# A change to a kernel

A Trainium2 kernel in raw Bass. Each change is traced through the code before it is run; then its result is given, and at the end why.

## The inputs

From the reference program:

~~~python
D_MODEL = 1024
BATCH = 1
SEQ = 512
DEPTH = 2
HEAD_DIM = 64
H_A = D_MODEL // HEAD_DIM
KV_A = 4
G_A = H_A // KV_A
WINDOW_A = 128
BLOCK_A = 128
H_B = D_MODEL // HEAD_DIM
DILATED_GROUPS = ((128, 1), (512, 4), (2048, 16))
N_GROUPS_B = len(DILATED_GROUPS)
BLOCK_B = 64
D_FF = -(-8 * D_MODEL // (3 * 256)) * 256
RMS_EPS = 1e-6
NEG = -1e30
DEPTH_2 = 1
CTX_LEN = 256
GRID_W = 64
H_M = 8
D_HM = 64
W_M = H_M * D_HM
H_R = 8
D_HR = 64
W_R = H_R * D_HR
MIX_W = W_M + W_R
W_LORA = 64
A_LORA = 64
G_LORA = 128
CONV_K = 3
CONV_CH = 2 * W_M + 3 * W_R
SECTION_WIDTHS = (W_M, W_M, W_R, W_R, W_R, W_M, W_M, 4 * H_M, W_LORA, W_LORA, A_LORA, G_LORA)
IN_COLS = sum(SECTION_WIDTHS)
SPLIT_POINTS = tuple(int(v) for v in np.cumsum(SECTION_WIDTHS)[:-1])
CHUNK = 64
N_GROUPS = 4
E_PER_GROUP = 8
N_EXPERTS = N_GROUPS * E_PER_GROUP
TOP_K_IN_GROUP = 2
D_EXPERT = 512
MOE_BLOCK = 256
ALPHA = (2.0 * DEPTH_2) ** 0.25
BETA = (8.0 * DEPTH_2) ** -0.25
DECAY_SCALE = math.exp(-0.5)
def setup_inputs(seed=0):
    out = dict(first_inputs(seed))
    for name, value in second_inputs(seed + 1).items():
        if name != "x":
            out[name + "_2"] = value
    return out
def setup_inputs(seed=0):
    import zlib
    import numpy as np
    out = dict(_drawn_inputs(seed))
    spreads = {}
    factors = {'norm_mix': 3.337,
     'sink_a': 21.344,
     'ctx_2': 3.955,
     'c_ctx_2': 3.542,
     'm_bias_i_2': 14.157,
     'm_bias_f_2': 2.698,
     'm_norm_w_2': 4.641,
     'r_kk_2': 138.409,
     'r_ka_2': 3.158,
     'r_norm_w_2': 4.119,
     'r_norm_b_2': 19.394,
     'ln2_b_2': 2.823,
     'rt_g_b_2': 19.681,
     'rt_e_b_2': 14.563}
    for name, (base, spread) in spreads.items():
        noise = np.random.default_rng([zlib.crc32(name.encode()), seed]).standard_normal(out[name].shape)
        drawn = base * np.exp(spread * noise) if base else spread * noise
        out[name] = jnp.asarray(drawn.astype(out[name].dtype))
    for name, factor in factors.items():
        out[name] = (out[name] * factor).astype(out[name].dtype)
    return out
~~~

## The kernel

This version passes the check below. Parts that the changes do not touch are left out, as marked.

~~~python
from contextlib import ExitStack
import numpy as np
import concourse.bass as bass
from concourse import mybir
F32 = mybir.dt.float32
F32R = mybir.dt.float32r
U32 = mybir.dt.uint32
FLAG = mybir.dt.bfloat16
ALU = mybir.AluOpType
ACT = mybir.ActivationFunctionType
AX = mybir.AxisListType
P = 128
D = 1024
DC = D // P
# ... lines 15 to 34 left out
        self.ring, self.stream, self.loaded, self.used, self.units = ring, stream, loaded, used, units
        self.hi_ready, self.lo_ready = hi_ready, lo_ready
        self.at, self.split, self.whole_units = 0, 0, 0
# ... lines 38 to 41 left out
    def write_hi(self, act, j, i):
        n = self.at + i
        act.wait_ge(self.loaded[n % RING], 16 * (j + (n // RING + 1)))
        if n >= 2:
            act.wait_ge(self.used, j * RING + (n - 1))
        act.copy(self.hi[n % 2][:, :], self.ring[n % RING][:, :]).then_inc(self.hi_ready, 1)
# ... lines 48 to 52 left out
    def write_lo(self, pool, j, i):
        n = self.at + i
        pool.wait_ge(self.hi_ready, j * RING + (self.split_at(n) + 1))
        pool.tensor_tensor(self.lo[n % RING][:, :], self.ring[n % RING][:, :],
                           self.hi[n % 2][:, :].bitcast(F32), ALU.subtract).then_inc(self.lo_ready, 1)
    def split_at(self, n):
        return n - self.whole_units
    def end(self, units, ahead=0):
        self.at += units
        self.split = ahead
    def parts(self, pe, j, i):
        n = self.at + i
        pe.wait_ge(self.lo_ready, j * RING + (self.split_at(n) + 1))
        return self.hi[n % 2], self.lo[n % RING]
# ... lines 67 to 77 left out
        last = max(0, min(units - RING + ahead, self.units - RING - self.at))
# ... lines 79 to 91 left out
def over(eng, count, step, body, least=2):
# ... lines 93 to 99 left out
def product(pe, dst, a, b, start, stop):
    pe.matmul(dst, a[0], b[0], start=start, stop=False)
    pe.matmul(dst, a[0], b[1], start=False, stop=False)
    return pe.matmul(dst, a[1], b[0], start=False, stop=stop)
# ... lines 104 to 106 left out
    def semaphores(self, name, names):
        fresh = [self.nc.alloc_semaphore(f"{name}_{n}") for n in names]
        if self.retired:
            self.nc.clear_and_free_semaphores(self.retired)
        self.retired = fresh
        return fresh
class Normed:
    NAMES = ("h_hi_ready", "h_lo_ready", "summed", "mean_ready", "root_ready", "rstd_ready", "turned", "columns_ready")
# ... lines 115 to 174 left out
    NAMES = ("squared", "added_up")
# ... lines 176 to 316 left out
    NAMES = ("ctx_summed", "ctx_mean_ready", "ctx_centered", "ctx_squared", "ctx_square_summed", "ctx_var_ready", "ctx_root_ready",
             "ctx_rstd_ready", "ctx_scaled", "ctx_placed", "ctx_hi_ready", "ctx_lo_ready", "ctx_stored")
    def __init__(self, c, src, parts, rows, scale, shift, kept):
        self.c, self.src, self.parts, self.rows, self.scale, self.shift, self.kept = c, src, parts, rows, scale, shift, kept
# ... lines 321 to 374 left out
def out_stage(nc, c, w, o, parts, x, name, kept=None, context=None):
# ... lines 376 to 469 left out
        chunk_done, copied, v_done, v_copied, scale_loaded, constants_loaded = normed.use(fresh)
# ... lines 471 to 555 left out
    NAMES = ("cleared", "spread_ready", "pick_ready", "rows_turned", "strips_added", "mod_ready", "mod1_ready")
# ... lines 557 to 559 left out
        self.c, self.w, self.cond, self.bias, self.mod, self.mod1 = c, w, cond, bias, mod, mod1
# ... lines 561 to 564 left out
        self.cleared, self.spread_ready, self.pick_ready, self.rows_turned, self.strips_added, self.mod_ready, self.mod1_ready = semaphores
# ... lines 566 to 575 left out
        unit = self.w.arrived(pe, 0, n)
# ... lines 577 to 593 left out
    def finish(self, dve):
        dve.wait_ge(self.strips_added, 1)
        total = self.c.bank[7][:, 0:2 * self.n_out].rearrange("p (m s) -> p m s", s=2)
        dve.tensor_tensor(self.mod[:, :, :], total, self.bias.unsqueeze(2).broadcast_to([P, self.n_out, 2]), ALU.add).then_inc(self.mod_ready, 1)
        dve.wait_ge(self.mod_ready, 1)
        dve.tensor_scalar(self.mod1[:, :, :], self.mod[:, :, :], 1.0, None, ALU.add).then_inc(self.mod1_ready, 1)
# ... lines 600 to 603 left out
def attention_stage(nc, c, w, items, name, sink, project=None, modulation=None):
# ... lines 605 to 833 left out
    items = []
# ... lines 835 to 848 left out
    items = []
# ... lines 850 to 852 left out
        cols = [slice(h * DH, (h + 1) * DH) for h in heads]
# ... lines 854 to 867 left out
        self.c, self.h, self.qk, self.scale = c, h, qk, scale
    def bank_of(self, pair, j):
        return self.c.bank[7 if pair or j % 2 else 4][:, :]
    def copy(self, eng, w, pair, j, done, copied):
        n = pair * self.chunks + j
        if n % 2 == 0:
            eng.wait_ge(done, n // 2 + 1)
        else:
            eng.wait_ge(w.used, w.at + n // 2 + 1)
        src, dst, rstd = self.bank_of(pair, j), self.qk[pair % 2][:, j, :], self.c.rstd[:, :]
        if j != 1:
            src, rstd = (v.rearrange("p (i r) -> p r i", r=4) for v in (src, rstd))
            dst = dst.rearrange("p (r i) -> p r i", r=4)
        if j % 2 == 0:
            eng.scalar_tensor_tensor(out=dst, in0=src, scalar=self.scale[:, pair:pair + 1], in1=rstd, op0=ALU.mult, op1=ALU.mult).then_inc(copied, 1)
        else:
            eng.tensor_tensor(dst, src, rstd, ALU.mult).then_inc(copied, 1)
# ... lines 885 to 888 left out
        copied_act, copied_dve, dist_loaded, dist_ready, constants_loaded = normed.use(c.semaphores(
            "v_b", normed.names() + ("copied_act", "copied_dve", "dist_loaded", "dist_ready", "constants_loaded")))
# ... lines 891 to 955 left out
DM = 512
MC = DM // P
NH = 8
CTX = 256
TA = CTX + T
TAT = TA // P
GRID_W = 64
ROWS = T // GRID_W
CONV_CHUNKS = 5 * MC
# ... lines 965 to 969 left out
U_IN = 16
U_IN_COLUMNS = 14
# ... lines 972 to 978 left out
class Entry:
    NAMES = ("zeroed", "mean_ready", "floor_ready", "power_ready", "power_root_ready", "x_scale_ready", "centered", "squared", "square_summed",
             "var_ready", "var_root_ready", "scale_ready", "scaled", "placed", "h_hi_ready", "h_lo_ready", "x_ready", "loaded", "stored")
    def __init__(self, c, x, kept, h, room, gain, scale, shift, pads, loads):
        self.c, self.x, self.kept, self.h, self.scale, self.shift, self.pads, self.loads = c, x, kept, h, scale, shift, pads, loads
# ... lines 984 to 991 left out
        for to, of in self.loads:
# ... lines 993 to 996 left out
    def finish(self, sp):
        sp.wait_ge(self.loaded, 16 * len(self.loads))
        sp.wait_ge(self.stored, 16)
# ... lines 1000 to 1019 left out
    def vector(self, dve, w):
# ... lines 1021 to 1028 left out
        for grid, seq in self.pads:
# ... lines 1030 to 1033 left out
        dve.scalar_tensor_tensor(out=self.z_scale, in0=c.bank[4], scalar=1.0 / D, in1=self.floor, op0=ALU.mult, op1=ALU.add).then_inc(self.var_ready, 1)
# ... lines 1035 to 1039 left out
        def low(k):
            dve.wait_ge(self.h_hi_ready, k + 1)
            dve.tensor_tensor(self.h[1][k][:, CTX:TA], self.z[:, k, :], self.h[0][k][:, CTX:TA].bitcast(F32), ALU.subtract).then_inc(self.h_lo_ready, 1)
# ... lines 1043 to 1048 left out
        w.write_lo(dve, 0, 1)
        dve.wait_ge(self.power_root_ready, 1)
        dve.reciprocal(self.x_scale, self.x_scale).then_inc(self.x_scale_ready, 1)
        dve.wait_ge(self.x_scale_ready, 1)
# ... lines 1053 to 1061 stand in the diff
        ins.then_inc(sem, 1)
        count[0] += 1
        if wait:
            eng.wait_ge(sem, count[0])
        return count[0]
    return step
GATE_NAMES = ("dve_step", "neg_ready", "exp_ready", "ln_ready", "pre_ready", "post_ready", "turned", "cleared")
class Gates:
    def __init__(self, nc, u, g, at):
# ... lines 1071 to 1073 left out
        self.low, self.b, self.m, g.inter, self.reset = (buffer(n, i) for i, n in enumerate(("low", "bm", "m", "inter", "reset")))
        self.small = nc.alloc_sbuf_tensor_at("gates_small", [GR, 2, TAT], F32, offset=at + 4 * TA * 5)
# ... lines 1076 to 1121 stand in the diff
        act.activation(b, b, ACT.Exp).then_inc(self.exp_ready, 1)
        act.wait_ge(self.exp_ready, 1)
        act.activation(b, b, ACT.Ln, bias=1.0).then_inc(self.ln_ready, 1)
    def exponents(self, act):
        act.wait_ge(self.pre_ready, 1)
        for x in (self.g.inter, self.reset, self.m):
            act.activation(x[0:GR, :], x[0:GR, :], ACT.Exp).then_inc(self.post_ready, 1)
    def tensor(self, pe, c):
        pe.wait_ge(self.post_ready, 3)
        pe.wait_ge(self.pre_ready, 1)
        for n in range(3 * TAT):
            a, t = n // TAT, n % TAT
# ... lines 1134 to 1155 stand in the diff
        return c.wide[n % 4][:, 0:T]
    def con(n):
        return c.wide[n % 4][:, T:TA]
    with nc.Block() as block:
        @block.sync
        def _(sp):
# ... lines 1162 to 1165 left out
            sp.wait_ge(w.used, w.at + U_IN_COLUMNS)
            for to, of in constants:
                sp.dma_start(to, of).then_inc(constants_loaded, 16)
# ... lines 1169 to 1200 stand in the diff
                if k % 4 == 0:
                    unit = w.parts(pe, 0, U_IN_COLUMNS + k // 4)
# ... lines 1203 to 1205 left out
                if k % 4 == 3:
                    mm.then_inc(w.used, 1)
            gates.tensor(pe, c)
# ... lines 1209 to 1261 stand in the diff
                    col = COLS["conv"] + (3 * dy + dx) * CONV_CHUNKS + m
# ... lines 1263 to 1286 stand in the diff
    w.end(U_IN)
def gates_stage(nc, c, u, g, constants):
    cols_copied, spread, spread_copied, constants_loaded = c.semaphores("gates", ("cols_copied", "spread", "spread_copied", "constants_loaded"))
    with nc.Block() as block:
        @block.sync
        def _(sp):
            for to, of in constants:
                sp.dma_start(to, of).then_inc(constants_loaded, 16)
            sp.wait_ge(constants_loaded, 16 * len(constants))
        @block.tensor
        def _(pe):
            for d in range(2):
                for mm in range(MC):
# ... lines 1300 to 1303 left out
                    end = 0 if d else P - 1
# ... lines 1305 to 1317 left out
def mlstm_stage(nc, c, u, g, hsum):
    with ExitStack() as ctx:
# ... lines 1320 to 1324 left out
        small = sb("small", [P, 3, 2, 4])
# ... lines 1326 to 1496 left out
LEVELS = 7
def rwkv_prepare_stage(nc, c, u, r, f, rates_of, mask_loads, ident, begun):
    N = 2 * MC
    RB = 2
    with ExitStack() as ctx:
        def sb(n, shape):
            return ctx.enter_context(nc.sbuf_tensor(f"rp_{n}", shape, F32))
        sg, rates = sb("sg", [P, TAT, 2, DM]), sb("rates", [P, DM + 2 * (P + 2)])
        rn = u.key_norm
        lw = u.lw, nc.alloc_sbuf_tensor_at("rp_lw1", [P, TA], F32, offset=c.x_at + 4 * (RB * (TA + TAT * (P + 1)) + 4))
# ... lines 1507 to 1510 left out
        edges = nc.alloc_sbuf_tensor_at("rp_edges", [P, 2, 2, MC, TAT], F32, offset=small_at)
# ... lines 1512 to 1514 left out
        grown = early[:, 2 * TA + 2 * T:2 * TA + 2 * T + MC * TA].rearrange("p (m t) -> p m t", t=TA)
        heads = early[:, 2 * TA + 2 * T + MC * TA:2 * TA + 2 * T + MC * TA + MC * P].rearrange("p (m q) -> p m q", q=P)
# ... lines 1517 to 1527 stand in the diff
        weights1, since = rates[:, 0:DM], rates[:, DM:].rearrange("p (d t) -> p d t", d=2)
        own, other = (slice(1, P + 1), slice(0, P)), (slice(0, P), slice(1, P + 1))
        def tiles(x):
            return x.rearrange("p (j t) -> p j t", t=P)
# ... lines 1532 to 1535 left out
        with nc.Block() as block:
            @block.sync
            def _(sp):
                sp.dma_start(rates[:, :], rates_of).then_inc(rates_loaded, 16)
                for to, of in mask_loads:
                    sp.dma_start(to, of).then_inc(masks_loaded, 16)
                for i, (m, d) in enumerate(order):
                    sp.wait_ge(m_done, i + 1)
                    first = ORDER[d][0]
# ... lines 1545 to 1563 left out
            def _(pe):
                def z(n):
                    j, d = n // 2, n % 2
                    if n == 0:
                        pe.wait_ge(rates_loaded, 16)
                        pe.wait_ge(lw_ready, 3)
                    if n >= 4:
                        pe.wait_ge(sg_ready, n - 3)
                    pe.matmul(c.bank[n % 4][:, :], lw[d][:, j * P:(j + 1) * P], (lowrank[:, 0, :], weights1)[d], start=True, stop=True).then_inc(z_done, 1)
                def summed_up(i):
# ... lines 1574 to 1576 left out
                    else:
                        pe.wait_ge(exp_ready, i - 1)
                    for j in range(TAT):
                        mm = pe.matmul(sums(i)[:, j // 3, j % 3, :], sg[:, j, d, m * P:(m + 1) * P], since[:, d, :], start=True, stop=True)
                    mm.then_inc(summed, 1)
# ... lines 1582 to 1589 stand in the diff
                def spread_root(m):
                    pe.wait_ge(rn_ready, 1)
# ... lines 1592 to 1595 left out
                    pe.matmul(c.wide[3][:, T:TA], heads[:, m, :], rn[:, T:TA], start=True, stop=True).then_inc(spread, 1)
# ... lines 1597 to 1603 left out
                def gate(m):
                    if m < 2:
                        pe.wait_ge(a_ready, MC)
                    else:
                        pe.wait_ge(g_ready, m - 1)
                    pe.matmul(c.bank[4 + m % 2][:, :], lowrank[:, 2, m * P:(m + 1) * P], u.lg[:, :], start=True, stop=True).then_inc(g_done, 1)
# ... lines 1610 to 1660 left out
                def exponents(i):
                    m, d = order[i]
                    act.wait_ge(summed, i + 1)
                    if i >= RB:
                        act.wait_ge(m_done, i - RB + 1)
                    act.activation(halves(down[:, i % RB, :, own[d]]), sums(i)[:, :, :, 0:P], ACT.Exp, scale=-DECAY)
                    act.activation(halves(down[:, i % RB, :, P * d:P * d + 1]), sums(i)[:, :, :, P:P + 1], ACT.Exp, scale=DECAY)
                    act.copy(edges[:, d, :, m, :].rearrange("p e (h j) -> p e h j", h=2),
                             sums(i)[:, :, :, P:P + 2].rearrange("p h j e -> p e h j")).then_inc(edges_ready, 1)
                    act.activation(halves(tiles(up[:, i % RB, :])), sums(i)[:, :, :, 0:P], ACT.Exp, scale=DECAY).then_inc(exp_ready, 1)
                def gate(m):
                    act.wait_ge(g_done, m + 1)
                    act.copy(r.g[:, m, :], c.bank[4 + m % 2][:, :]).then_inc(g_ready, 1)
# ... lines 1674 to 1708 left out
            def _(dve):
# ... lines 1710 to 1729 left out
                def gain(d):
                    step(dve.tensor_tensor(f.gain[:, d, :, :], edges[:, d, 1, :, :], edges[:, d, 0, :, :], ALU.subtract))
                    pairs = list(zip(ORDER[d], ORDER[d][1:]))
                    for now, then in pairs:
                        add = dve.tensor_tensor(f.gain[:, d, :, now:now + 1], f.gain[:, d, :, now:now + 1], edges[:, d, 0, :, then:then + 1], ALU.add)
                        if (now, then) == pairs[-1]:
# ... lines 1736 to 1742 stand in the diff
                norm(0)
                norm(1)
# ... lines 1745 to 1755 left out
                for i, (m, d) in enumerate(order):
                    x = out[:, i % RB, :, :, :]
                    if i == N - 1:
                        dve.wait_ge(edges_ready, N - 1)
# ... lines 1760 to 1792 left out
        S, S2 = [sb(f"S{d}", [P, MC, DH]) for d in both], [sb(f"S2{d}", [P, MC, DH]) for d in both]
# ... lines 1794 to 1805 left out
        side = [c.bank[4:6], c.bank[6:8]]
# ... lines 1807 to 2205 left out
    NAMES = ("hn_heads_ready", "hn_summed", "hn_centered", "hn_squared", "hn_square_summed", "hn_var_ready", "hn_root_ready", "hn_rstd_ready",
             "hn_gain_ready", "hn_spread", "hn_shift_ready", "hn_scaled", "hn_gained", "hn_mixed_ready", "x_back")
# ... lines 2208 to 2272 left out
    NAMES = ("norm_step", "measured", "root_ready")
    def __init__(self, sb, steps):
        self.parts, self.stats, self.rstd, self.eps = sb("norm_parts", [P, 2, 6]), sb("norm_stats", [P, steps, 2]), sb("norm_rstd", [P, steps]), sb("norm_eps", [P, 1])
# ... lines 2276 to 2278 left out
    def begin(self, dve):
        self.step = chain_of(dve, self.norm_step)
        self.step(dve.memset(self.eps[:, :], LN_EPS))
    def vector(self, dve, n, src, mid, dst, scale, shift):
        for i in range(2):
            self.step(dve.bn_stats(self.parts[:, i, :], src[:, i * T:(i + 1) * T]), i == 1)
        dve.bn_aggr(self.stats[:, n, :], self.parts[:, :, :].rearrange("p i s -> p (i s)")).then_inc(self.measured, 1)
        dve.wait_ge(self.measured, n + 1)
        dve.scalar_tensor_tensor(out=mid, in0=src, scalar=self.stats[:, n, 0:1], in1=scale, op0=ALU.subtract, op1=ALU.mult)
        dve.wait_ge(self.root_ready, n + 1)
        self.step(dve.reciprocal(self.rstd[:, n:n + 1], self.rstd[:, n:n + 1]))
        return dve.scalar_tensor_tensor(out=dst, in0=mid, scalar=self.rstd[:, n:n + 1], in1=shift, op0=ALU.mult, op1=ALU.add)
# ... lines 2291 to 2303 left out
        eg, sums, group = sb("eg", [P, TT, E_GROUPS]), sb("sums", [P, TT, 8]), sb("group", [P, TT])
# ... lines 2305 to 2307 left out
        turn_of, low, high = sb("turn_of", [P, 2, TT]), sb("low", [P, 2, TT]), sb("high", [P, 2, TT])
# ... lines 2309 to 2311 left out
        sb("pad", [P, (wide_at - nc.sbuf_base) // 4])
# ... lines 2313 to 2327 left out
        before, total = counts[:, 0:TT * EXPERTS], counts[:, TT * EXPERTS:]
# ... lines 2329 to 2610 left out
        gate, scale, shift = self.rows
# ... lines 2612 to 2629 left out
        def finish(t):
            y = self.both[t][:, 1, :]
            dve.wait_ge(self.mean_ready, t + 1)
            dve.scalar_tensor_tensor(out=y, in0=self.x[:, t, :], scalar=self.neg[:, t:t + 1], in1=scale, op0=ALU.add, op1=ALU.mult).then_inc(self.finished, 1)
            dve.wait_ge(self.root_ready, t + 1)
            dve.reciprocal(self.rstd[:, t:t + 1], self.rstd[:, t:t + 1]).then_inc(self.finished, 1)
            dve.wait_ge(self.finished, 2 * t + 2)
            for cols in [slice(0, D)] if t < TT - 1 else [slice(0, T), slice(T, D)]:
                dve.scalar_tensor_tensor(out=y[:, cols], in0=y[:, cols], scalar=self.rstd[:, t:t + 1], in1=shift[:, cols],
                                         op0=ALU.mult, op1=ALU.add).then_inc(self.placed, 1)
# ... lines 2640 to 2650 left out
    def at(n, place, shape, dt=F32):
# ... lines 2652 to 2662 left out
    blank, held, begun = sb("blank", [P, 1]), sb("held", [P, 2]), sb("begun", [P, 2])
# ... lines 2664 to 2726 left out
            def step(e, j2, s):
                if 1 <= s <= EXPERTS - AHEAD:
                    pool.wait_ge(x_turned, e + s)
                    take_rows(e, j2, s + AHEAD - 1, 2 * e + 2 * s + AHEAD - 2)
                if s >= 1:
                    g = s - 1
                    pool.wait_ge(low_read, e + (g + 2))
                    pool.wait_ge(high_read, e + (g + 2))
                    indices(give[g % 2][:, :], route.slots[:, 1, bass.ds(TT * j2 + r + TT * g, 1)],
                            2 * e + min(2 * s + AHEAD - 1, EXPERTS + s - 1))
                    pool.indirect_dma_start(pair_rows, bass.IndirectOffsetOnAxis(give[g % 2][:, 0:1], 0), results[:, g % 2, :], None,
                                            bounds_check=last_pair, oob_is_err=False).then_inc(scattered[g % 2], 16)
# ... lines 2739 to 2866 left out
    e.hi, e.lo, e.rounds_ready, e.slots_ready = hi, lo, rounds_ready, slots_ready
# ... lines 2868 to 2878 left out
def second_block(nc, c, w, a, x, mod, mod1, mod_rows, ctx_parts, out, upto, dump):
    with ExitStack() as block_ctx:
        def sb(n, shape, dt=F32):
            return block_ctx.enter_context(nc.sbuf_tensor(n, shape, dt))
# ... lines 2883 to 2890 left out
        def at(part, which=0, plus=False):
            return lambda k: (mod1 if plus else mod)[:, part * DC + k, which:which + 1]
        with ExitStack() as mixer_ctx:
            def sm(n, shape, dt=F32):
                return mixer_ctx.enter_context(nc.sbuf_tensor(n, shape, dt))
# ... lines 2896 to 2903 left out
            hsum, mixed = view(0, TT, DM), view(0, DC, T)
# ... lines 2905 to 2907 left out
            f.stored, f.first_here = [[nc.alloc_semaphore(f"factors_{n}{d}") for d in range(2)] for n in ("stored", "first")]
            f.first = [late[:, 2048:4096].rearrange("p (m a t) -> p m a t", m=MC, a=4)]
            f.scratch = nc.dram_tensor("factors", [2, TAT, P, MC, 4, P], F32, kind="Internal").ap()
            with ExitStack() as in_ctx:
                def si(n, shape, dt=F32):
                    return in_ctx.enter_context(nc.sbuf_tensor(n, shape, dt))
                conv_at = -(-nc.sbuf_base // 32) * 32
                u.conv = si("conv", [P, CONV_CHUNKS, TA])
# ... lines 2916 to 2922 stand in the diff
                    raw = smm("gate_raw", [P, 2 * TA])
                    at_v1 = -(-nc.sbuf_base // 32) * 32
# ... lines 2925 to 2927 left out
                    with ExitStack() as p_ctx:
                        def sp_(n, shape, dt=F32):
                            return p_ctx.enter_context(nc.sbuf_tensor(n, shape, dt))
                        sp_("after_v1", [P, 2 * UNIT - TAT * NH * (DH + 1)])
                        room = u.conv[:, :, :].rearrange("p m t -> p (m t)")
                        kept = nc.dram_tensor("x_mixing", [P, DC, T], F32, kind="Internal").ap()
# ... lines 2934 to 2940 left out
                        entry = Entry(c, x, kept, h_parts, room[:, 5632:5632 + (DC + 6) * T].rearrange("p (k t) -> p k t", t=T),
                                      COLS["norm_final"], at(1, 0, True), at(0, 0), pads, loads)
                        gates = Gates(nc, u, g, c.x_at)
                        u.pair = nc.alloc_sbuf_tensor_at("pair_rows", [P, 8, P], F32, offset=c.ring_at + 4 * 16 * P)
                        u.never = nc.alloc_sbuf_tensor_at("never", [P, 2, P], F32, offset=c.ring_at + 4 * 24 * P)
                        r.lowrank = nc.alloc_sbuf_tensor_at("lowrank", [P, 3, DM], F32, offset=c.ring_at + 4 * 2 * TAT * 4 * P)
# ... lines 2947 to 2961 left out
                masks, wide = Bag(), 2 * 4 * P + 2 * (LEVELS - 1) * DH + DH
# ... lines 2963 to 2994 left out
COLS = {}
def columns(names):
    at = 0
    for n, wide in names:
        COLS[n] = at
# ... lines 3000 to 3008 left out
        w.hi = [first.enter_context(nc.sbuf_tensor(f"unit_hi{i}", [P, UNIT], F32R)) for i in range(2)]
# ... lines 3010 to 3023 left out
            parts = [layer.enter_context(nc.sbuf_tensor(f"ctx_{n}", [P, DC, CTX], F32R)) for n in ("hi", "lo")]
# ... lines 3025 to 3051 left out
def program(nc, a, out, upto=99, dump=None):
    with ExitStack() as ctx:
# ... lines 3054 to 3056 left out
        ring, lo = [], []
# ... lines 3058 to 3062 left out
        c.wide = [ctx.enter_context(nc.psum_tensor(f"wide{i}", [P, 1024], F32)) for i in range(4)]
# ... lines 3064 to 3066 left out
        c.cols = sb("cols", [P, N_COLS])
# ... lines 3068 to 3071 left out
                    nc.alloc_semaphore("used"), nc.alloc_semaphore("unit_hi_ready"), nc.alloc_semaphore("unit_lo_ready"), units)
        w.lo = lo
# ... lines 3074 to 3094 left out
def by_column_chunk(wt):
    return unitize(blocks(wt).reshape(-1, P, P))
# ... lines 3097 to 3102 left out
def first_block_units(i):
# ... lines 3104 to 3117 left out
    for m in range(DC):
        cols = slice(m * P, (m + 1) * P)
        yield by_column_chunk(np.concatenate([b[:, g, s, cols] for g in range(3) for s in range(2)], 1))
# ... lines 3121 to 3134 stand in the diff
        if s < EXPERTS:
            yield by_row_chunk(i["ex_gate_2"][0, s])
            yield by_row_chunk(i["ex_up_2"][0, s])
# ... lines 3138 to 3155 left out
def mixer_constants():
# ... lines 3157 to 3162 left out
    before = [i[:, None] < i[None, :], i[:, None] > i[None, :]]
# ... lines 3164 to 3171 left out
    for k in range(LEVELS - 1):
        in_block = i[:, None] >> (k + 1) == i[None, :] >> (k + 1)
        high, low = i[:, None] >> k & 1, i[None, :] >> k & 1
# ... lines 3175 to 3183 left out
def arrays_of(i):
    i = {k: np.asarray(v) for k, v in i.items()}
    dist_a, dist_b = distances()
    q_scale_a, q_scale_b = query_scales()
# ... lines 3188 to 3199 stand in the diff
    weights1[DH:], weights1[0] = i["r_wB_2"][0].reshape(P, DM)[DH:], i["r_w0_2"][0].reshape(2, DM)[1]
    return {
        "weights": np.concatenate([*first_block_units(i), *second_block_units(i)]),
# ... lines 3203 to 3231 left out
~~~

## The check

Each version is built for the chip and then run in the instruction-level simulator with its race detector on. The run must end, and the outputs must be finite and agree with the reference within bounds. A version can fail by a data race, a semaphore race, a deadlock, NaN or inf, wrong values, a read of memory that it has not written, or a refusal by the build. The simulator fills memory that was never written with NaN and refuses most reads of bytes that still belong to an earlier tile. The race detector takes semaphore waits and drains, with what follows from them, as order. Queue order serves between TensorE's matmuls and transposes, except in the row-tile case below; on another engine it does not order a compute instruction's write after an earlier compute instruction's read, whatever the distance. It also counts as data races, when nothing orders them, two engines on one PSUM bank and 32-partition quadrant, reads included; two matmuls from different row tiles of one tiling mode into one bank and quadrant; and two Pool instructions in which different Q7 cores both read or both write the same 16 partitions, the cores being counted from each operand's start partition. A wait on an engine's compute instruction covers its earlier compute instructions. Most reads of SBUF or PSUM bytes last written under another tensor's name are refused, padding included.

## Change 1, to the kernel above

~~~diff
--- before.py
+++ after.py
@@ -1053,9 +1053,11 @@
         for k in range(DC):
             dve.scalar_tensor_tensor(out=self.x[:, k, :], in0=self.x[:, k, :], scalar=self.gain(k), in1=self.x_scale, op0=ALU.mult,
                                      op1=ALU.mult).then_inc(self.x_ready, 1)
+        w.write_lo(dve, 0, 2)
 ORDER = ([0, 1, 2, 3, 4, 5], [1, 0, 5, 4, 3, 2])
 SIDE = (0, 32)
 GR = 40
+GATES_AT = 1
 def chain_of(eng, sem):
     count = [0]
     def step(ins, wait=True):
@@ -1076,46 +1078,61 @@
         g.bm, g.rows = self.b, (self.low, self.reset, self.m)
     def use(self, semaphores):
         (self.dve_step, self.neg_ready, self.exp_ready, self.ln_ready, self.pre_ready, self.post_ready, self.turned, self.cleared) = semaphores
-    def vector(self, dve):
-        R = slice(0, GR)
-        u, g, small = self.u, self.g, self.small
-        low, m, b, reset = (x[R, :] for x in (self.low, self.m, self.b, self.reset))
+    def gpsimd(self, pool):
+        g = self.g
+        pool.memset(g.bm[:, :], 0.0).then_inc(self.cleared, 1)
+        pool.memset(g.inter[:, :], 0.0).then_inc(self.cleared, 1)
+        pool.memset(self.reset[0:GR, :], 1.0).then_inc(self.cleared, 1)
+        pool.memset(self.small[:, :, :], 0.0).then_inc(self.cleared, 1)
+        pool.wait_ge(self.cleared, 4)
+        pool.memset(self.reset[0:32, 0:TA:P], 0.0).then_inc(self.cleared, 1)
+        pool.memset(self.reset[32:GR, P - 1:TA:P], 0.0).then_inc(self.cleared, 1)
+    def of(self, x):
+        return x[0:GR, :]
+    def begin(self, dve):
+        self.step = chain_of(dve, self.dve_step)
+        low, b, lf = self.of(self.low), self.of(self.b), self.u.lf[0:GR, :]
+        dve.wait_ge(self.cleared, 6)
+        self.step(dve.tensor_scalar(low, lf, 0.0, None, ALU.min))
+        dve.scalar_tensor_tensor(out=b, in0=low, scalar=2.0, in1=lf, op0=ALU.mult, op1=ALU.subtract).then_inc(self.neg_ready, 1)
+    def rates(self, dve):
+        low = self.of(self.low)
+        dve.wait_ge(self.ln_ready, 1)
+        self.step(dve.tensor_tensor(low, low, self.of(self.b), ALU.subtract))
+    def scan_forward(self, dve):
+        side = slice(0, 32)
+        self.step(dve.tensor_tensor_scan(self.m[side, :], self.low[side, :], self.u.li[side, :], 0.0, ALU.add, ALU.max), False)
+        self.step(dve.tensor_tensor_scan(self.b[side, :], self.reset[side, :], self.low[side, :], 0.0, ALU.mult, ALU.add), False)
+    def scan_backward(self, dve):
+        side = slice(32, GR)
+        for lo, hi, init in ((0, CTX, 0.0), (CTX, TA, self.m[side, 0:1])):
+            def back(x):
+                return x[side, lo:hi][:, ::-1]
+            self.step(dve.tensor_tensor_scan(back(self.b), back(self.reset), back(self.low), 0.0, ALU.mult, ALU.add), False)
+            self.step(dve.tensor_tensor_scan(back(self.m), back(self.low), back(self.u.li), init, ALU.add, ALU.max))
+    def edges(self, dve):
+        low, b, m = (self.of(x) for x in (self.low, self.b, self.m))
+        small, ends = self.small, (slice(P - 1, TA, P), slice(0, TA, P))
+        self.step(dve.tensor_tensor(low, self.u.li[0:GR, :], b, ALU.subtract), False)
+        for d in range(2):
+            side = slice(SIDE[d], SIDE[d] + NH)
+            last = self.m[side, ends[d]]
+            self.step(dve.tensor_copy(small[side, 1, :], self.b[side, ends[d]]), False)
+            if d == 0:
+                self.step(dve.tensor_copy(small[side, 0, 1:TAT], last[:, 0:TAT - 1]), False)
+            else:
+                self.step(dve.tensor_copy(small[side, 0, 2:TAT - 1], last[:, 3:TAT]), False)
+                self.step(dve.tensor_copy(small[side, 0, 0:1], last[:, 1:2]), False)
+                self.step(dve.tensor_copy(small[side, 0, TAT - 1:TAT], last[:, 0:1]))
+        self.step(dve.tensor_tensor(b, b, m, ALU.subtract))
+    def finish(self, dve):
+        g, small = self.g, self.small
         def tiles(x):
-            return x.rearrange("p (j t) -> p j t", t=P)
-        step = chain_of(dve, self.dve_step)
-        dve.memset(g.bm[:, :], 0.0).then_inc(self.cleared, 1)
-        dve.memset(g.inter[:, :], 0.0).then_inc(self.cleared, 1)
-        dve.wait_ge(self.cleared, 2)
-        step(dve.memset(reset, 1.0))
-        step(dve.memset(self.reset[0:32, 0:TA:P], 0.0))
-        step(dve.memset(self.reset[32:GR, P - 1:TA:P], 0.0))
-        step(dve.tensor_scalar(low, u.lf[R, :], 0.0, None, ALU.min))
-        dve.scalar_tensor_tensor(out=b, in0=low, scalar=2.0, in1=u.lf[R, :], op0=ALU.mult, op1=ALU.subtract).then_inc(self.neg_ready, 1)
-        dve.wait_ge(self.ln_ready, 1)
-        step(dve.tensor_tensor(low, low, b, ALU.subtract))
-        for side, rev in ((slice(0, 32), False), (slice(32, GR), True)):
-            if not rev:
-                step(dve.tensor_tensor_scan(self.m[side, :], self.low[side, :], u.li[side, :], 0.0, ALU.add, ALU.max))
-                step(dve.tensor_tensor_scan(self.b[side, :], self.reset[side, :], self.low[side, :], 0.0, ALU.mult, ALU.add))
-            else:
-                for lo, hi, init in ((0, CTX, 0.0), (CTX, TA, self.m[side, 0:1])):
-                    def back(x):
-                        return x[side, lo:hi][:, ::-1]
-                    step(dve.tensor_tensor_scan(back(self.m), back(self.low), back(u.li), init, ALU.add, ALU.max))
-                    step(dve.tensor_tensor_scan(back(self.b), back(self.reset), back(self.low), 0.0, ALU.mult, ALU.add))
-        step(dve.tensor_tensor(low, u.li[R, :], b, ALU.subtract))
-        step(dve.tensor_tensor(b, b, m, ALU.subtract))
-        step(dve.memset(small[:, :, :], 0.0))
-        for d in range(2):
-            side = slice(SIDE[d], SIDE[d] + 8)
-            end = 0 if d else P - 1
-            step(dve.tensor_copy(small[side, 1, :], g.bm[side, end:TA:P]))
-            for before, tile in zip(ORDER[d], ORDER[d][1:]):
-                at = before * P + end
-                step(dve.tensor_copy(small[side, 0, tile:tile + 1], self.m[side, at:at + 1]))
-        step(dve.tensor_tensor(tiles(g.inter[R, :]), tiles(b), small[:, 0, :].unsqueeze(2).broadcast_to([GR, TAT, P]), ALU.add))
-        step(dve.tensor_tensor(tiles(reset), tiles(low), small[:, 1, :].unsqueeze(2).broadcast_to([GR, TAT, P]), ALU.add))
-        dve.tensor_scalar(m, m, -1.0, None, ALU.mult).then_inc(self.pre_ready, 1)
+            return x[0:GR, :].rearrange("p (j t) -> p j t", t=P)
+        self.step(dve.tensor_tensor(tiles(g.inter), tiles(self.b), small[:, 0, :].unsqueeze(2).broadcast_to([GR, TAT, P]), ALU.add), False)
+        self.step(dve.tensor_tensor(tiles(self.reset), tiles(self.low), small[:, 1, :].unsqueeze(2).broadcast_to([GR, TAT, P]), ALU.add), False)
+        self.step(dve.tensor_scalar(self.of(self.m), self.of(self.m), -1.0, None, ALU.mult))
+        dve.tensor_copy(small[0:1, 0, 0:1], small[0:1, 0, 0:1]).then_inc(self.pre_ready, 1)
     def logarithm(self, act):
         b = self.b[0:GR, :]
         act.wait_ge(self.neg_ready, 1)
@@ -1134,22 +1151,22 @@
             pe.matmul(c.bank[6 + n // 9][:, n % 9 * GR:(n % 9 + 1) * GR], self.g.rows[a][0:GR, t * P:(t + 1) * P],
                       c.ident[0:GR, 0:GR], start=True, stop=True).then_inc(self.turned, 1)
 def project_in_stage(nc, c, w, h, u, pads, entry, gates, constants):
-    items = [("conv", m) for m in range(CONV_CHUNKS)] + [("lw", 0), ("la", 0), ("lg", 0), ("li", 0), ("lf", 0)]
-    items += [("mo", m) for m in range(MC)]
-    chunk_of = []
-    for kind, m in items:
-        chunk_of.append(chunk_of[-1] + (kind != "lf") if chunk_of else 0)
-    chunk_done, copied, convolved, v_copied_act, v_copied_dve, silu_done, ones_written, constants_loaded, *rest = c.semaphores(
+    items = [("mixed", 0), ("lw", 0), ("lg", 0)] + [("mo", m) for m in range(MC)] + [("conv", m) for m in range(CONV_CHUNKS)]
+    CONV_FIRST = len(items) - CONV_CHUNKS
+    chunk_done, copied, convolved, v_copied_act, v_copied_dve, silu_done, ones_written, constants_loaded, blank, *rest = c.semaphores(
         "proj_in", ("chunk_done", "copied", "convolved", "v_copied_act", "v_copied_dve", "silu_done", "ones_written",
-                    "constants_loaded") + Entry.NAMES + GATE_NAMES)
+                    "constants_loaded", "blank") + Entry.NAMES + GATE_NAMES)
     entry.use(rest[:len(Entry.NAMES)])
     gates.use(rest[len(Entry.NAMES):])
-    ends = [i + 1 == len(items) or chunk_of[i + 1] != chunk_of[i] for i in range(len(items))]
-    ends = [e and chunk_of[i] % 2 == 1 for i, e in enumerate(ends)]
-    CONV, U_CONV = 12, CONV_CHUNKS // 2
+    ends = [n % 2 == 1 or n + 1 == len(items) for n in range(len(items))]
+    def latent_only(m):
+        return m // MC in (0, 2)
+    taps = [8 if latent_only(m) else 10 for m in range(CONV_CHUNKS)]
+    def convolved_by(m):
+        return sum(taps[:m + 1])
     def complete(eng, n):
         if ends[n]:
-            eng.wait_ge(w.used, w.at + chunk_of[n] // 2 + 1)
+            eng.wait_ge(w.used, w.at + n // 2 + 1)
         else:
             eng.wait_ge(chunk_done, sum(not e for e in ends[:n + 1]))
     def lat(n):
@@ -1169,32 +1186,31 @@
             sp.wait_ge(constants_loaded, 16 * len(constants))
         @block.gpsimd
         def _(pool):
-            pool.wait_ge(w.lo_ready, w.split_at(w.at + U_CONV + 1))
-            for n in range(U_CONV + 1, U_IN):
-                w.write_lo(pool, 0, n)
+            for part in (u.li, u.lf):
+                pool.memset(part[:, :], 0.0).then_inc(blank, 1)
+            pool.wait_ge(entry.stored, 16)
+            gates.gpsimd(pool)
             pool.wait_ge(w.used, w.at + U_IN)
             pool.memset(u.v1[:, :, :, DH:DH + 1], 1.0).then_inc(ones_written, 1)
         @block.tensor
         def _(pe):
             entry.tensor(pe)
             for n, (kind, m) in enumerate(items):
-                q = chunk_of[n]
-                if kind != "lf" and q % 2 == 0:
-                    unit = w.parts(pe, 0, q // 2)
+                if n % 2 == 0:
+                    unit = w.parts(pe, 0, n // 2)
                 if n >= 4:
                     pe.wait_ge(copied, n - 3)
-                first = P // 2 if kind == "lf" else 0
-                wide = P // 2 if kind in ("la", "li", "lf") else P
-                parts = [(lat(n), slice(CTX, TA))] + ([(con(n), slice(0, CTX))] if kind not in ("mo", "lg") else [])
+                parts = [(lat(n), slice(CTX, TA))]
+                if kind in ("mixed", "lw") or kind == "conv" and not latent_only(m):
+                    parts.append((con(n), slice(0, CTX)))
                 for dst, toks in parts:
                     if n == 0 and toks.start == 0:
                         pe.wait_ge(entry.loaded, 16 * len(entry.loads))
                     for k in range(DC):
                         if n == 0 and toks.start == CTX:
                             pe.wait_ge(entry.h_lo_ready, k + 1)
-                        b = (q % 2 * DC + k) * P + first
-                        mm = product(pe, dst[0:wide, :], [part[:, b:b + wide] for part in unit], [part[k][:, toks] for part in h],
-                                     k == 0, k == DC - 1)
+                        b = (n % 2 * DC + k) * P
+                        mm = product(pe, dst, [part[:, b:b + P] for part in unit], [part[k][:, toks] for part in h], k == 0, k == DC - 1)
                 mm.then_inc(w.used if ends[n] else chunk_done, 1)
             pe.wait_ge(copied, len(items))
             for k in range(DC):
@@ -1209,53 +1225,70 @@
         @block.scalar
         def _(act):
             def silu(m):
-                act.wait_ge(convolved, CONV * (m + 1))
-                act.activation(u.conv[:, m, :], u.conv[:, m, :], ACT.Silu).then_inc(silu_done, 1)
+                act.wait_ge(convolved, convolved_by(m))
+                at = CTX if latent_only(m) else 0
+                act.activation(u.conv[:, m, at:TA], u.conv[:, m, at:TA], ACT.Silu).then_inc(silu_done, 1)
             w.write_hi(act, 0, 0)
             entry.scalar(act, lambda: w.write_hi(act, 0, 1))
             act.wait_ge(entry.zeroed, 4)
             act.wait_ge(entry.loaded, 16 * len(entry.loads))
             for n, (kind, m) in enumerate(items):
                 complete(act, n)
-                if n >= 1 and ends[n - 1] and chunk_of[n] // 2 + 1 < U_IN:
-                    w.write_hi(act, 0, chunk_of[n] // 2 + 1)
+                if n >= 2 and n % 2 == 0:
+                    w.write_hi(act, 0, n // 2 + 1)
                 if kind == "conv":
                     grid, seq = pads[m % 2]
                     if m >= 2:
-                        act.wait_ge(convolved, CONV * (m - 1))
-                    act.copy(seq[:, 1:CTX + 1], con(n))
-                    act.copy(grid[:, 1:ROWS + 1, 1:GRID_W + 1], lat(n).rearrange("p (r x) -> p r x", x=GRID_W)).then_inc(copied, 1)
+                        act.wait_ge(convolved, convolved_by(m - 2))
+                    if m == 0:
+                        act.wait_ge(entry.x_ready, DC)
+                    middle = c.cols[:, COLS["conv"] + 4 * CONV_CHUNKS + m:COLS["conv"] + 4 * CONV_CHUNKS + m + 1]
+                    if not latent_only(m):
+                        act.copy(seq[:, 1:CTX + 1], con(n))
+                        act.activation(u.conv[:, m, 0:CTX], con(n), ACT.Copy, scale=middle)
+                    act.copy(grid[:, 1:ROWS + 1, 1:GRID_W + 1], lat(n).rearrange("p (r x) -> p r x", x=GRID_W))
+                    act.activation(u.conv[:, m, CTX:TA], lat(n), ACT.Copy, scale=middle).then_inc(copied, 1)
                     if 3 <= m < 3 + 2 * MC:
                         silu(m - 3)
+                    if m == GATES_AT + 1:
+                        gates.logarithm(act)
+                    if m == GATES_AT + 9:
+                        gates.exponents(act)
                 elif kind == "lw":
                     act.activation(u.lw[:, CTX:TA], lat(n), ACT.Tanh)
                     act.activation(u.lw[:, 0:CTX], con(n), ACT.Tanh).then_inc(copied, 1)
-                elif kind == "la":
-                    act.copy(u.la[0:64, CTX:TA], lat(n)[0:64, :])
-                    act.copy(u.la[0:64, 0:CTX], con(n)[0:64, :]).then_inc(copied, 1)
+                elif kind == "mixed":
+                    act.copy(u.la[:, CTX:TA], lat(n))
+                    act.copy(u.la[:, 0:CTX], con(n))
+                    act.wait_ge(blank, 2)
+                    for dst, at in ((u.li, 0), (u.lf, 64)):
+                        for side in SIDE:
+                            to, of = slice(side, side + NH), slice(at + side, at + side + NH)
+                            act.activation(dst[to, CTX:TA], lat(n)[of, :], ACT.Identity, bias=u.bias[of, :])
+                            last = act.activation(dst[to, 0:CTX], con(n)[of, :], ACT.Identity, bias=u.bias[of, :])
+                    last.then_inc(copied, 1)
                 elif kind == "lg":
                     act.activation(u.lg[:, :], lat(n), ACT.Sigmoid).then_inc(copied, 1)
-                elif kind in ("li", "lf"):
-                    dst, b = (u.li, u.bias[0:64, 0:1]) if kind == "li" else (u.lf, u.bias[0:64, 1:2])
-                    act.activation(dst[:, CTX:TA], lat(n)[0:64, :], ACT.Identity, bias=b)
-                    act.activation(dst[:, 0:CTX], con(n)[0:64, :], ACT.Identity, bias=b).then_inc(copied, 1)
                 else:
                     act.activation(u.mo[:, m, :], lat(n), ACT.Sigmoid).then_inc(copied, 1)
             w.write_hi(act, 0, U_IN - 1)
-            gates.logarithm(act)
-            gates.exponents(act)
             act.wait_ge(w.used, w.at + U_IN)
             for t in range(3):
                 act.copy(u.v1[:, t, :, 0:DH], c.bank[t].rearrange("p (h e) -> p h e", e=DH)).then_inc(v_copied_act, 1)
         @block.vector
         def _(dve):
             entry.vector(dve, w)
+            w.write_lo(dve, 0, 3)
             for m in range(CONV_CHUNKS):
                 grid, seq = pads[m % 2]
-                if m >= 2 and m % 2 == 0:
-                    w.write_lo(dve, 0, m // 2 + 1)
-                dve.wait_ge(copied, m + 1)
-                at = CONV * m
+                if m == 0:
+                    w.write_lo(dve, 0, 4)
+                elif m % 2 == 1:
+                    w.write_lo(dve, 0, (m + 9) // 2)
+                elif m == CONV_CHUNKS - 2:
+                    w.write_lo(dve, 0, U_IN_COLUMNS)
+                dve.wait_ge(copied, CONV_FIRST + m + 1)
+                at, step = convolved_by(m - 1), 0
                 go = u.conv[:, m, CTX:TA].rearrange("p (r x) -> p r x", x=GRID_W)
                 so = u.conv[:, m, 0:CTX]
                 def weight(dy, dx):
@@ -1263,24 +1296,35 @@
                     return c.cols[:, col:col + 1]
                 def shifted(dy, dx):
                     return grid[:, dy:dy + ROWS, dx:dx + GRID_W]
-                dve.tensor_scalar(go, shifted(0, 0), weight(0, 0), None, ALU.mult).then_inc(convolved, 1)
-                dve.tensor_scalar(so, seq[:, 0:CTX], weight(1, 0), None, ALU.mult).then_inc(convolved, 1)
-                step = 2
-                for tap in range(1, 9):
+                for n, tap in enumerate((0, 1, 2, 3, 5, 6, 7, 8)):
                     dy, dx = tap // 3, tap % 3
-                    dve.wait_ge(convolved, at + step - (1 if tap <= 3 else 0))
+                    paired = not latent_only(m)
+                    if n >= 1:
+                        dve.wait_ge(convolved, at + step - (1 if paired and n <= 2 else 0))
                     dve.scalar_tensor_tensor(out=go, in0=shifted(dy, dx), scalar=weight(dy, dx), in1=go,
                                              op0=ALU.mult, op1=ALU.add).then_inc(convolved, 1)
                     step += 1
-                    if tap <= 2:
-                        dve.wait_ge(convolved, at + step - 1)
-                        dve.scalar_tensor_tensor(out=so, in0=seq[:, tap:tap + CTX], scalar=weight(1, tap), in1=so,
+                    if paired and n < 2:
+                        if n == 1:
+                            dve.wait_ge(convolved, at + step - 1)
+                        dve.scalar_tensor_tensor(out=so, in0=seq[:, 2 * n:2 * n + CTX], scalar=weight(1, 2 * n), in1=so,
                                                  op0=ALU.mult, op1=ALU.add).then_inc(convolved, 1)
                         step += 1
-                assert step == CONV
-            dve.wait_ge(copied, items.index(("lf", 0)) + 1)
-            dve.wait_ge(entry.stored, 16)
-            gates.vector(dve)
+                assert step == taps[m]
+                if m == GATES_AT:
+                    dve.wait_ge(copied, 1)
+                    gates.begin(dve)
+                if m == GATES_AT + 3:
+                    gates.rates(dve)
+                if m == GATES_AT + 4:
+                    gates.scan_forward(dve)
+                if m == GATES_AT + 5:
+                    gates.scan_backward(dve)
+                if m == GATES_AT + 6:
+                    gates.edges(dve)
+                if m == GATES_AT + 7:
+                    gates.finish(dve)
+            w.write_lo(dve, 0, U_IN - 1)
             dve.wait_ge(w.used, w.at + U_IN)
             for t in range(3, TAT):
                 dve.tensor_copy(u.v1[:, t, :, 0:DH], c.bank[t].rearrange("p (h e) -> p h e", e=DH)).then_inc(v_copied_dve, 1)
@@ -1517,11 +1561,11 @@
         lowrank = r.lowrank
         (z_done, sg_ready, kap_ready, a_done, a_ready, grown_ready, rn_ready, heads_ready,
          spread, kh_ready, kmod_ready, rk_ready, minus_ready, bonus_done, bonus_ready, g_done, g_ready, turned, v_copied, rates_loaded, summed,
-         edges_ready, exp_ready, m_done, masks_loaded, one_ka_ready, gain_step, edge_ready, gain_ready, padded, lw_ready) = c.semaphores("rp", (
+         edges_ready, exp_ready, m_done, masks_loaded, one_ka_ready, gain_step, edge_ready, gain_ready, lw_ready) = c.semaphores("rp", (
              "z_done", "sg_ready", "kap_ready", "a_done", "a_ready", "grown_ready",
              "rn_ready", "heads_ready", "spread", "kh_ready", "kmod_ready", "rk_ready", "minus_ready", "bonus_done", "bonus_ready", "g_done",
              "g_ready", "turned", "v_copied", "rates_loaded", "summed", "edges_ready", "exp_ready", "m_done",
-             "masks_loaded", "one_ka_ready", "gain_step", "edge_ready", "gain_ready", "padded", "lw_ready"))
+             "masks_loaded", "one_ka_ready", "gain_step", "edge_ready", "gain_ready", "lw_ready"))
         col = lambda name, m: c.cols[:, COLS[name] + m:COLS[name] + m + 1]
         rr, kk, rv = (u.conv[:, n * MC:(n + 1) * MC, :] for n in (2, 3, 4))
         order = [(m, d) for m in range(MC) for d in range(2)]
@@ -1582,8 +1626,6 @@
                 def a(m):
                     if m >= 1:
                         pe.wait_ge(a_ready, m)
-                    else:
-                        pe.wait_ge(padded, 1)
                     ms = slice(m * P, (m + 1) * P)
                     pe.matmul(c.wide[2][:, 0:T], lowrank[:, 1, ms], u.la[:, CTX:TA], start=True, stop=True)
                     pe.matmul(c.wide[2][:, T:TA], lowrank[:, 1, ms], u.la[:, 0:CTX], start=True, stop=True).then_inc(a_done, 1)
@@ -1736,7 +1778,6 @@
                             add.then_inc(edge_ready, 1)
                         else:
                             step(add)
-                dve.memset(u.la[64:P, :], 0.0).then_inc(padded, 1)
                 dve.tensor_scalar(one_ka[:, :], c.cols[:, COLS["r_ka"]:COLS["r_ka"] + MC], -1.0, 1.0, ALU.mult, ALU.add).then_inc(one_ka_ready, 1)
                 dve.tensor_copy(heads.rearrange("p m (a q) -> p (m a) q", a=2), c.ident[:, 0:P:16].unsqueeze(2).broadcast_to([P, 2 * MC, DH])).then_inc(heads_ready, 1)
                 dve.reciprocal(rn[:, :], rn[:, :]).then_inc(rn_ready, 1)
@@ -2916,7 +2957,7 @@
                 gates_at = -(-nc.sbuf_base // 32) * 32
                 u.lw, u.la, u.lg = si("lw", [P, TA]), si("la", [P, TA]), si("lg", [P, T])
                 f.first.append(nc.alloc_sbuf_tensor_at("first_factors", [P, MC, 4, P], F32, offset=gates_at))
-                u.bias = si("gate_bias", [64, 16])[:, 0:2]
+                u.bias = si("gate_bias", [P, 16])[:, 0:1]
                 with ExitStack() as m_ctx:
                     def smm(n, shape, dt=F32):
                         return m_ctx.enter_context(nc.sbuf_tensor(n, shape, dt))
@@ -3121,14 +3162,16 @@
     yield by_column_chunk(i["w_out_b"][0])
     yield gate_and_up(i["w_gate"][1], i["w_up"][1])
     yield by_column_chunk(i["w_down"][1])
+LA_ROWS = np.concatenate([np.arange(32 * q + NH, 32 * q + NH + 16) for q in range(4)])
 def second_block_units(i):
     w_in = i["w_in_2"][0]
     at = np.cumsum([0, DM, DM, DM, DM, DM, DM, DM, 4 * NH, 64, 64, 64, P])
     mv, mo, gates, lw_f, lw_b, la, lg = [w_in[:, at[n]:at[n + 1]] for n in range(5, 12)]
-    zeros = np.zeros((D, P), w_in.dtype)
-    pad = lambda n: zeros[:, :n]
-    gate = lambda n: [gates[:, n * NH:(n + 1) * NH], pad(24), gates[:, (n + 2) * NH:(n + 3) * NH], pad(24)]
-    yield by_column_chunk(np.concatenate([w_in[:, :5 * DM], lw_f, lw_b, la, pad(64), lg, *gate(0), *gate(1), mo], 1))
+    mixed = np.zeros((D, P), w_in.dtype)
+    mixed[:, LA_ROWS] = la
+    for q, group in enumerate((0, 2, 1, 3)):
+        mixed[:, 32 * q:32 * q + NH] = gates[:, group * NH:(group + 1) * NH]
+    yield by_column_chunk(np.concatenate([mixed, lw_f, lw_b, lg, mo, w_in[:, :5 * DM], np.zeros((D, P), w_in.dtype)], 1))
     yield by_row_chunk(mv)
     yield by_row_chunk(i["w_out_2"][0])
     for s in range(EXPERTS + 1):
@@ -3188,12 +3231,12 @@
     of = lambda name: i[name + "_2"][0].reshape(-1)
     cols = [i["norm_mix"][0], i["norm_mix"][1], i["norm_ffn"][0], i["norm_ffn"][1], i["norm_final"], of("conv_w"), of("r_w0"),
             of("r_a0"), of("r_kk"), of("r_ka"), of("r_bonus"), of("m_norm_w"), of("r_norm_w"), of("r_norm_b")]
-    gate_bias = np.zeros((64, 2), np.float32)
+    gate_bias = np.zeros((P, 1), np.float32)
     for n, name in enumerate(("m_bias_i_2", "m_bias_f_2")):
-        gate_bias[0:NH, n], gate_bias[32:32 + NH, n] = i[name][0]
+        gate_bias[64 * n:64 * n + NH, 0], gate_bias[64 * n + 32:64 * n + 32 + NH, 0] = i[name][0]
     lowrank = np.zeros((P, 3, DM), np.float32)
     lowrank[:DH, 0, :], lowrank[DH, 0, :] = i["r_wB_2"][0].reshape(P, DM)[:DH], i["r_w0_2"][0].reshape(2, DM)[0]
-    lowrank[:64, 1, :], lowrank[:, 2, :] = i["r_aB_2"][0], i["r_gB_2"][0]
+    lowrank[LA_ROWS, 1, :], lowrank[:, 2, :] = i["r_aB_2"][0], i["r_gB_2"][0]
     rt = np.concatenate([i["rt_g_2"][0], i["rt_e_2"][0]], 1)
     constants = mixer_constants()
     weights1 = np.zeros((P, DM), np.float32)
~~~

### Trace

1. Hunks in order.
- `Entry.vector` gains `w.write_lo(dve, 0, 2)`; `GATES_AT = 1`.
- `Gates`: memsets of `bm`, `inter`, `reset`, `small` move to Pool (`cleared` to 6); VectorE work splits into `begin` … `finish`, with many steps unwaited.
- `project_in_stage`: 27 items, `mixed`, `lw`, `lg`, `mo` before `conv`; new semaphore `blank`; `taps` 8 or 10; `latent_only`.
- Pool: drops `write_lo`, memsets `u.li`, `u.lf`.
- TensorE: unit `n // 2`, full width into `c.wide[n % 4]`.
- ScalarE: middle tap into `u.conv`, `mixed` evacuation, `logarithm` and `exponents` inside the loop.
- VectorE: all `write_lo`, eight taps, gate phases at m = 1, 4, 5, 6, 7, 8.
- `padded` and the `u.la` memset go.
- `u.bias` becomes [128, 1]; host `mixed`, `LA_ROWS`, `gate_bias`, `lowrank`.

2. Unit counts. 7 + 20 = 27 items, `CONV_FIRST` = 7. `ends` holds for odd n and n = 26, giving 14 increments of `w.used`, equal to `U_IN_COLUMNS`. Host columns: 128 + 128 + 128 + 512 + 2560 + 128 pad = 28 chunks = 14 units.
- `write_hi`: units 0, 1, then n = 2 … 26 give 2 … 14, then 15.
- `write_lo`: 1, 2 in `Entry.vector` (unit 0 is in lines left out), 3, 4, odd m = 1 … 17 give 5 … 13, m = 18 gives 14, m = 19 gives (19 + 9) // 2 = 14 again, then 15.

Unit 14 is written twice, so `lo_ready` gains one extra increment.

3. Following the double `write_lo(14)`. With base = `split_at(w.at)`, the m = 18 write brings `lo_ready` to base + 15, the m = 19 write to base + 16, unit 15 to base + 17. TensorE's `w.parts(pe, 0, 14)` waits base + 15 and comes after `pe.wait_ge(copied, len(items))` = 27. The m = 19 rewrite is issued before `dve.wait_ge(copied, 27)` and writes the same `lo` slot. TensorE's wait of base + 15 covers only the m = 18 write. Nothing orders the rewrite against TensorE's reads of that slot, and the two VectorE writes are separated only by `convolved` waits on instructions before the second. That is a data race late in the stage. Further, `parts(15)` waits base + 16, which the duplicate meets, so TensorE reads unit 15's `lo` unordered with its write. This is certain, unless something fails earlier.

4. A cycle through the weight path? `write_hi(k)` waits `used` ≥ at + k − 1 and sits at n = 2k − 2, after `complete(n)`; items 2k − 4 and 2k − 3 are done. `write_lo(5)` at m = 1 needs ScalarE at n = 8, which needs conv 0 (n = 7) evacuated, TensorE item 8 (unit 4, written at m = 0) and `x_ready`; all precede it. `write_lo(4)` needs n = 6, unit 3: available. At m = 17, unit 13 needs ScalarE n = 24 (conv 17); n = 23 waited `convolved_by(14)`, already done. At m = 18, unit 14 needs ScalarE at n = 26, which needs unit 13, and n = 25 waited `convolved_by(16)`: done. No cycle. `logarithm` (ScalarE m = 2) waits `neg_ready` from VectorE's end of m = 1, which needs only `copied` ≥ 9 and `cleared`. `exponents` (m = 10) waits for `finish` at m = 8. Both resolve.

5. `mixed` evacuation, the first new ScalarE block. `dst[to]` starts at partition 0 or 32; input and bias start at 0, 32, 64, 96, each 8 partitions. The Trainium skill does not say whether an activation's output may start in another quadrant than its input; the starts are quadrant boundaries and input and bias match. This stays an open possibility of refusal. `act.wait_ge(blank, 2)` orders the Pool memsets before the writes. Are the memsets themselves ordered? They open the Pool block without a wait; the definition of `u.li`, `u.lf` over `raw` is left out. `u.bias` is read at n = 0, while `constants` load after `w.used ≥ at + 14`; whether `gate_bias` is in `entry.loads` or `constants` is left out. If in `constants`, the old read at items 23–24 carried no wait on it either, which points to `entry.loads`, awaited by `act.wait_ge(entry.loaded, …)`.

6. Pool against Pool. The check counts two Pool instructions where different cores both read or write the same 16 partitions, counted from the operand's start. `reset[0:GR]` starts at 0: partitions 32–39 go to core 2. `reset[32:GR, …]` starts at 32: core 0. `pool.wait_ge(self.cleared, 4)` lies between them. The last two memsets touch disjoint partitions. `pool.wait_ge(entry.stored, 16)` covers the `x` bytes at `c.x_at`, provided the store follows the `x_ready` writes (left out).

7. `u.conv` overlaps `room`. ScalarE's first write at m = 0 follows `act.wait_ge(entry.x_ready, DC)`, which covers earlier VectorE work of `Entry`. First tap reads `go` after `copied` ≥ 8, whose increment sits on the last activation. Pads reuse waits `convolved_by(m - 2)`. Tap waits for a paired m: n = 1 waits at + 1 (go), `so` waits at + 2, n = 2 waits at + 3, n = 3 at + 5. All correct. For `latent_only` chunks the conv evacuation and taps do not write `u.conv[:, m, 0:CTX]`; its later readers are left out and come after this stage.

8. Gate phases on VectorE.
- `begin`: `min` awaited before the product. `rates` waits `ln_ready`.
- `scan_forward` is unwaited, but `convolved` waits of m = 6 cover it.
- `scan_backward`: each `m` scan waits, covering `init`.
- `edges`: the subtract into `low` is unwaited; the last copy waits, then `b − m` follows. `small[side, 1]` now copies `b` before the subtraction of `m`; the old code copied `g.bm`, the same buffer, after it. Old: low + (b − m)[end]; new: low + b[end]. Values change, unless compensated elsewhere, which no printed line does.
- `finish`: `inter`, `reset`, `m` are distinct; the third step waits for all. The final copy of `small` follows that wait.
- `exponents`: Exp of li − b + b[end] without −m stays finite for ordinary gate magnitudes.
- Index mapping for d = 1: tile 0←1, 5←0, 2..4←3..5, matches `ORDER[1]`.

9. PSUM: `gates.tensor` and banks are unchanged in order; `lat` and `con` readers are ScalarE alone. `u.la` rows outside `LA_ROWS` hold gate values and meet zero rows of `lowrank`.

10. Weighing. Wrong values from step 8 appear only at the end. A refusal in step 5 is possible but unsupported. The first certain fault is the duplicate `write_lo(dve, 0, 14)` at m = 19: in program terms every wait is still met by a definite increment of one engine in queue order, so the damage should show as TensorE reading a `lo` slot unordered with VectorE's write. The forecast is a data race.

Verdict before the run: it fails with a data race (chance of passing: 3 in 100).

### Result

The version failed with a data race.

~~~text
RaceCondition: Single-core race (core 0)
WRITE(ring_lo2_51) without proper synchronization with prior op READ(ring_lo2_51) which is PE instruction #8127, but this WRITE is only synchronized with PE instructions through #8110.
Prior Instruction I-11721 :  PE Matmult out=[dt.float32@wide2_set+512:[[1024, 128], [1, 512]]] in=[dt.float32r@ring_lo2_51_set:[[2048, 128], [1, 512]], dt.float32r@in_hi_10560_set+640:[[6144, 128], [1, 128]]] start_tensor_calc=False stop_tensor_calc=False tile_size=(128, 128) tile_position=(0, 0) 
Current Instruction I-12595 : DVE TensorTensor wait:S[unit_hi_ready]>=131 out=[dt.float32r@ring_lo2_51_set:[[2048, 128], [1, 2048]]] in=[dt.float32@ring2_set:[[2048, 128], [1, 2048]], dt.float32@in_unit_hi0_10563_set:[[2048, 128], [1, 2048]]] op=AluOpType.subtract  update:S[unit_lo_ready]++1
~~~

## Trying a fix

Step 3: I-12595 is the m = 19 rewrite of unit 14 in `ring_lo2`; PE #8127 is the unit's k = 0 matmul into bank 5, known only through #8110. One write must go, at m = 18. Step 8's lost `m` at `small[side, 1]` is mended too.

~~~diff
--- before.py
+++ after.py
@@ -1118,5 +1118,5 @@
             side = slice(SIDE[d], SIDE[d] + NH)
             last = self.m[side, ends[d]]
-            self.step(dve.tensor_copy(small[side, 1, :], self.b[side, ends[d]]), False)
+            self.step(dve.tensor_tensor(small[side, 1, :], self.b[side, ends[d]], last, ALU.subtract), False)
             if d == 0:
                 self.step(dve.tensor_copy(small[side, 0, 1:TAT], last[:, 0:TAT - 1]), False)
@@ -1286,6 +1286,4 @@
                 elif m % 2 == 1:
                     w.write_lo(dve, 0, (m + 9) // 2)
-                elif m == CONV_CHUNKS - 2:
-                    w.write_lo(dve, 0, U_IN_COLUMNS)
                 dve.wait_ge(copied, CONV_FIRST + m + 1)
                 at, step = convolved_by(m - 1), 0
~~~

Odd m now writes units 5 to 14 once each, so `lo_ready` matches the waits of units 14 and 15, and TensorE reads unit 14 only after its single write. ScalarE writes `hi` of unit 14 without needing m = 19, so no cycle arises. The subtraction restores b − m at the tile ends, with no new wait needed. A pass is more likely than not; left-out users of `u.conv`, `u.li` or the ring may hide another fault. Chance of passing: 72 in 100.

The patched version passed the check.

The run confirms the two hunks together; it does not isolate either, and the patched version was not run on a chip. The patch cures the race and gives up the m = 18 place for unit 14's `write_lo`, one chunk earlier. "One write must go, at m = 18" is too strong: dropping the m = 19 one also leaves a single write.

## Why change 1 failed

The deciding rule, which the message applies, is that a compute instruction's write must be ordered, by waits or drains and what follows from them, after every earlier read of its bytes by another engine. Before the change, VectorE and Pool each wrote different units, each unit once, so a unit's wait on `lo_ready` stood for its only write.

The extra increment lets `w.parts` for unit 15 pass before its write, so by the code a chip could read the `lo` slot before that write (not run).

The trace in hindsight. Step 2 found the duplicate and step 3 named the reported pair. One clause of step 3 is false: "separated only by `convolved` waits". A `copied` wait and the `hi_ready` wait also lie between the two VectorE writes, and the `convolved` waits of m = 18 cover the first write, so those two are ordered. Step 9 is loose: of the `u.la` rows outside `LA_ROWS`, the first eight of each 32 hold gate values, and the last eight hold zeros from the zero columns of `mixed`.

The build accepted the activations, which settles step 5's doubt about a refusal. Step 5's placing of `gate_bias` was a guess; steps 2, 6 and 7 rested partly on left-out lines. The patched version restores b − m at the tile ends, which step 8 had found lost; no run shows what that loss alone does to the outputs.

To carry over. When the producer calls of a counted weight ring are rescheduled through index formulas, list the unit written on every trip, the last included, and check that each unit appears exactly once. A duplicate that does not wait for the slot's readers can rewrite it under them, and its extra increment lets later waits on that semaphore pass one write early.
